# Retuning of the RWKV chunk-solve waits and moving small prep operations from GpSimd to VectorE

A Trainium2 kernel in Tile, reviewed for correctness before it was run.

## The reference

~~~python
import math
import jax, jax.numpy as jnp
from jax import lax
import numpy as np
D_MODEL = 2048
BATCH = 1
SEQ = 256
DEPTH = 1
DEC_BATCH = 8
DEC_SEQ = 1
PAST_LEN = 2048
PAGE_SIZE = 128
HEAD_DIM = 64
ATT_WIDTH = D_MODEL // 2
N_Q_HEADS = ATT_WIDTH // HEAD_DIM
N_KV_HEADS = 4
GQA_GROUP = N_Q_HEADS // N_KV_HEADS
KV_WIDTH = N_KV_HEADS * HEAD_DIM
RWKV_WIDTH = D_MODEL - ATT_WIDTH
RWKV_HEADS = RWKV_WIDTH // HEAD_DIM
WINDOW = 128
BLOCK = 128
N_BUCKETS = 32
MAX_DISTANCE = 128
DECAY_LORA = 64
AAA_LORA = 64
GATE_LORA = 128
D_FF = 5504
ATT_COLS = ATT_WIDTH + 2 * KV_WIDTH
SHIFT_COLS = 3 * RWKV_WIDTH + DECAY_LORA + AAA_LORA + GATE_LORA
IN_COLS = ATT_COLS + SHIFT_COLS
RMS_EPS = 1e-5
GN_EPS = 64e-5
FFN_RES = 0.5
kernel_name = "hymba_swa_sink_rwkv7_macaron_step"
def rmsnorm(x, g):
    xf = x.astype(jnp.float32)
    y = xf * lax.rsqrt(jnp.mean(xf * xf, axis=-1, keepdims=True) + RMS_EPS)
    return (y * g.astype(jnp.float32)).astype(x.dtype)
def swiglu(x, wg, wu, wd):
    return (jax.nn.silu(x @ wg) * (x @ wu)) @ wd
def t5_bucket(dist):
    n = jnp.maximum(dist, 0)
    max_exact = N_BUCKETS // 2
    nf = jnp.maximum(n, 1).astype(jnp.float32)
    large = max_exact + (jnp.log(nf / max_exact) / math.log(MAX_DISTANCE / max_exact)
                         * (N_BUCKETS - max_exact)).astype(jnp.int32)
    large = jnp.minimum(large, N_BUCKETS - 1)
    return jnp.where(n < max_exact, n, large)
def sink_attention(q, k, v, dist, valid, rel_bias, sinks):
    bias = rel_bias.astype(jnp.float32)[t5_bucket(dist)]
    bias = jnp.transpose(bias, (2, 0, 1)).reshape(N_KV_HEADS, GQA_GROUP, *dist.shape)
    s = jnp.einsum('...qhgd,...khd->...hgqk', q, k).astype(jnp.float32) * (HEAD_DIM ** -0.5) + bias
    s = jnp.where(valid[..., None, None, :, :], s, -jnp.inf)
    sink = sinks.astype(jnp.float32).reshape(N_KV_HEADS, GQA_GROUP)[:, :, None, None]
    m = jnp.maximum(jnp.max(s, axis=-1, keepdims=True), sink)
    p = jnp.exp(s - m)
    denom = jnp.sum(p, axis=-1, keepdims=True) + jnp.exp(sink - m)
    return jnp.einsum('...hgqk,...khd->...qhgd', (p / denom).astype(v.dtype), v)
def swa_prompt(q, k, v, rel_bias, sinks):
    B, S = q.shape[:2]
    nb = S // BLOCK
    qb = q.reshape(B, nb, BLOCK, N_KV_HEADS, GQA_GROUP, HEAD_DIM)
    pad = ((0, 0), (BLOCK, 0), (0, 0), (0, 0))
    kp = jnp.pad(k, pad).reshape(B, nb + 1, BLOCK, N_KV_HEADS, HEAD_DIM)
    vp = jnp.pad(v, pad).reshape(B, nb + 1, BLOCK, N_KV_HEADS, HEAD_DIM)
    kc = jnp.concatenate([kp[:, :-1], kp[:, 1:]], axis=2)
    vc = jnp.concatenate([vp[:, :-1], vp[:, 1:]], axis=2)
    qi = jnp.arange(BLOCK)[:, None]
    kj = jnp.arange(2 * BLOCK)[None, :]
    dist = BLOCK + qi - kj
    blk = jnp.arange(nb)[:, None, None]
    valid = (dist >= 0) & (dist <= WINDOW) & ((blk > 0) | (kj >= BLOCK))
    o = sink_attention(qb, kc, vc, dist, valid, rel_bias, sinks)
    L = min(WINDOW, S)
    return o.reshape(B, S, ATT_WIDTH), k[:, S - L:], v[:, S - L:]
def swa_decode(q, k, v, k_buf, v_buf, rel_bias, sinks):
    B, T = q.shape[:2]
    L = k_buf.shape[1]
    kc = jnp.concatenate([k_buf.astype(k.dtype), k], axis=1)
    vc = jnp.concatenate([v_buf.astype(v.dtype), v], axis=1)
    qi = jnp.arange(T)[:, None]
    kj = jnp.arange(L + T)[None, :]
    dist = L + qi - kj
    valid = (dist >= 0) & (dist <= WINDOW)
    o = sink_attention(q.reshape(B, T, N_KV_HEADS, GQA_GROUP, HEAD_DIM), kc, vc, dist, valid, rel_bias, sinks)
    return o.reshape(B, T, ATT_WIDTH), kc[:, -L:], vc[:, -L:]
def wkv_scan(S0, r, logw, k, v, kk, a):
    xs = tuple(jnp.swapaxes(t, 0, 1) for t in (r, logw, k, v, kk, a))
    def step(S, inp):
        r_t, lw_t, k_t, v_t, kk_t, a_t = inp
        sa = jnp.einsum('bhij,bhj->bhi', S, -kk_t)
        S = (S * jnp.exp(lw_t)[:, :, None, :] + sa[..., None] * (kk_t * a_t)[:, :, None, :]
             + v_t[..., None] * k_t[:, :, None, :])
        return S, jnp.einsum('bhij,bhj->bhi', S, r_t)
    S, ys = lax.scan(step, S0.astype(jnp.float32), xs)
    return S, jnp.swapaxes(ys, 0, 1)
def rwkv_time_mix(proj, shift0, wkv0, mu, w0, w2, a0, a2, g2, k_k, k_a, r_k, ln_w, ln_b):
    f32 = jnp.float32
    B, T = proj.shape[:2]
    prev = jnp.concatenate([shift0[:, None].astype(proj.dtype), proj[:, :-1]], axis=1)
    xm = (proj + mu * (prev - proj)).astype(f32)
    o1, o2, o3 = RWKV_WIDTH, 2 * RWKV_WIDTH, 3 * RWKV_WIDTH
    o4, o5 = o3 + DECAY_LORA, o3 + DECAY_LORA + AAA_LORA
    r, k, v = xm[..., :o1], xm[..., o1:o2], xm[..., o2:o3]
    wl, al, gl = xm[..., o3:o4], xm[..., o4:o5], xm[..., o5:]
    w = -jax.nn.softplus(-(w0.astype(f32) + jnp.tanh(wl) @ w2.astype(f32))) - 0.5
    logw = -jnp.exp(w)
    a = jax.nn.sigmoid(a0.astype(f32) + al @ a2.astype(f32))
    g = jax.nn.sigmoid(gl) @ g2.astype(f32)
    kk = k * k_k.astype(f32)
    k = k * (1.0 + (a - 1.0) * k_a.astype(f32))
    hs = lambda t: t.reshape(B, T, RWKV_HEADS, HEAD_DIM)
    r, logw, k, v, kk, a = hs(r), hs(logw), hs(k), hs(v), hs(kk), hs(a)
    kk = kk / jnp.maximum(jnp.sqrt(jnp.sum(kk * kk, axis=-1, keepdims=True)), 1e-12)
    S, y = wkv_scan(wkv0, r, logw, k, v, kk, a)
    mean = jnp.mean(y, axis=-1, keepdims=True)
    var = jnp.mean((y - mean) ** 2, axis=-1, keepdims=True)
    yn = ((y - mean) * lax.rsqrt(var + GN_EPS)).reshape(B, T, RWKV_WIDTH) * ln_w.astype(f32) + ln_b.astype(f32)
    bonus = jnp.sum(r * k * r_k.astype(f32), axis=-1, keepdims=True) * v
    out = (yn + bonus.reshape(B, T, RWKV_WIDTH)) * g
    return out, proj[:, -1], S
def trunk_layer(x, attend, shift0, wkv0, lp):
    (n1, f1g, f1u, f1d, nm, w_in, sinks, mu, w0, w2, a0, a2, g2,
     k_k, k_a, r_k, ln_w, ln_b, w_out, n2, f2g, f2u, f2d) = lp
    B, T = x.shape[:2]
    x = x + FFN_RES * swiglu(rmsnorm(x, n1), f1g, f1u, f1d)
    h = rmsnorm(x, nm)
    proj = h @ w_in
    q = proj[..., :ATT_WIDTH].reshape(B, T, N_Q_HEADS, HEAD_DIM)
    k = proj[..., ATT_WIDTH:ATT_WIDTH + KV_WIDTH].reshape(B, T, N_KV_HEADS, HEAD_DIM)
    v = proj[..., ATT_WIDTH + KV_WIDTH:ATT_COLS].reshape(B, T, N_KV_HEADS, HEAD_DIM)
    o_att, k_buf, v_buf = attend(q, k, v, sinks)
    o_rwkv, shift, S = rwkv_time_mix(proj[..., ATT_COLS:], shift0, wkv0, mu, w0, w2, a0, a2, g2,
                                     k_k, k_a, r_k, ln_w, ln_b)
    mixed = jnp.concatenate([o_att, o_rwkv.astype(o_att.dtype)], axis=-1)
    x = x + mixed @ w_out
    x = x + FFN_RES * swiglu(rmsnorm(x, n2), f2g, f2u, f2d)
    return x, k_buf, v_buf, S, shift
def setup_inputs(seed: int = 0) -> dict:
    key = jax.random.key(seed)
    ks = jax.random.split(key, 32)
    f32 = jnp.float32
    nrm = lambda k, shape, s: s * jax.random.normal(k, shape, f32)
    L_win = min(WINDOW, PAST_LEN)
    ramp = (jnp.arange(RWKV_WIDTH, dtype=f32) / (RWKV_WIDTH - 1)) ** 0.85
    return {
        "x_prompt": nrm(ks[0], (BATCH, SEQ, D_MODEL), 1.0),
        "x_sample": nrm(ks[1], (DEC_BATCH, DEC_SEQ, D_MODEL), 1.0),
        "cache_k": nrm(ks[2], (DEPTH, DEC_BATCH, L_win, N_KV_HEADS, HEAD_DIM), 1.0),
        "cache_v": nrm(ks[3], (DEPTH, DEC_BATCH, L_win, N_KV_HEADS, HEAD_DIM), 1.0),
        "state_wkv": nrm(ks[4], (DEPTH, DEC_BATCH, RWKV_HEADS, HEAD_DIM, HEAD_DIM), 0.5),
        "state_shift": nrm(ks[5], (DEPTH, DEC_BATCH, SHIFT_COLS), 1.0),
        "rel_bias": nrm(ks[6], (N_BUCKETS, N_Q_HEADS), 0.5),
        "ffn1_norm": 1.0 + nrm(ks[7], (DEPTH, D_MODEL), 0.02),
        "ffn1_w_gate": nrm(ks[8], (DEPTH, D_MODEL, D_FF), D_MODEL ** -0.5),
        "ffn1_w_up": nrm(ks[9], (DEPTH, D_MODEL, D_FF), D_MODEL ** -0.5),
        "ffn1_w_down": nrm(ks[10], (DEPTH, D_FF, D_MODEL), D_FF ** -0.5),
        "mix_norm": 1.0 + nrm(ks[11], (DEPTH, D_MODEL), 0.02),
        "w_in": nrm(ks[12], (DEPTH, D_MODEL, IN_COLS), D_MODEL ** -0.5),
        "attn_sinks": nrm(ks[13], (DEPTH, N_Q_HEADS), 0.5),
        "shift_mu": jax.random.uniform(ks[14], (DEPTH, SHIFT_COLS), f32),
        "decay_w0": -6.0 + 5.0 * ramp[None, :] + nrm(ks[15], (DEPTH, RWKV_WIDTH), 0.05),
        "decay_w2": nrm(ks[16], (DEPTH, DECAY_LORA, RWKV_WIDTH), 0.1 * DECAY_LORA ** -0.5),
        "aaa_a0": nrm(ks[17], (DEPTH, RWKV_WIDTH), 0.1),
        "aaa_a2": nrm(ks[18], (DEPTH, AAA_LORA, RWKV_WIDTH), AAA_LORA ** -0.5),
        "gate_g2": nrm(ks[19], (DEPTH, GATE_LORA, RWKV_WIDTH), GATE_LORA ** -0.5),
        "key_k": 0.85 + nrm(ks[20], (DEPTH, RWKV_WIDTH), 0.02),
        "key_a": 1.0 + nrm(ks[21], (DEPTH, RWKV_WIDTH), 0.02),
        "bonus_r_k": nrm(ks[22], (DEPTH, RWKV_HEADS, HEAD_DIM), 0.1),
        "ln_x_w": 1.0 + nrm(ks[23], (DEPTH, RWKV_WIDTH), 0.02),
        "ln_x_b": nrm(ks[24], (DEPTH, RWKV_WIDTH), 0.02),
        "w_out": nrm(ks[25], (DEPTH, D_MODEL, D_MODEL), D_MODEL ** -0.5),
        "ffn2_norm": 1.0 + nrm(ks[26], (DEPTH, D_MODEL), 0.02),
        "ffn2_w_gate": nrm(ks[27], (DEPTH, D_MODEL, D_FF), D_MODEL ** -0.5),
        "ffn2_w_up": nrm(ks[28], (DEPTH, D_MODEL, D_FF), D_MODEL ** -0.5),
        "ffn2_w_down": nrm(ks[29], (DEPTH, D_FF, D_MODEL), D_FF ** -0.5),
        "final_norm": 1.0 + nrm(ks[30], (D_MODEL,), 0.02),
    }
def reference(x_prompt, x_sample, cache_k, cache_v, state_wkv, state_shift, rel_bias,
              ffn1_norm, ffn1_w_gate, ffn1_w_up, ffn1_w_down, mix_norm, w_in, attn_sinks,
              shift_mu, decay_w0, decay_w2, aaa_a0, aaa_a2, gate_g2, key_k, key_a, bonus_r_k,
              ln_x_w, ln_x_b, w_out, ffn2_norm, ffn2_w_gate, ffn2_w_up, ffn2_w_down, final_norm):
    xp, xs = x_prompt, x_sample
    B = x_prompt.shape[0]
    kp_l, vp_l, sp_l, shp_l = [], [], [], []
    ks_l, vs_l, ss_l, shs_l = [], [], [], []
    for l in range(DEPTH):
        lp = (ffn1_norm[l], ffn1_w_gate[l], ffn1_w_up[l], ffn1_w_down[l], mix_norm[l], w_in[l],
              attn_sinks[l], shift_mu[l], decay_w0[l], decay_w2[l], aaa_a0[l], aaa_a2[l], gate_g2[l],
              key_k[l], key_a[l], bonus_r_k[l], ln_x_w[l], ln_x_b[l], w_out[l],
              ffn2_norm[l], ffn2_w_gate[l], ffn2_w_up[l], ffn2_w_down[l])
        shift0 = jnp.zeros((B, SHIFT_COLS), x_prompt.dtype)
        wkv0 = jnp.zeros((B, RWKV_HEADS, HEAD_DIM, HEAD_DIM), jnp.float32)
        xp, kp, vp, sp, shp = trunk_layer(
            xp, lambda q, k, v, s: swa_prompt(q, k, v, rel_bias, s), shift0, wkv0, lp)
        xs, kd, vd, sd, shd = trunk_layer(
            xs, lambda q, k, v, s, l=l: swa_decode(q, k, v, cache_k[l], cache_v[l], rel_bias, s),
            state_shift[l], state_wkv[l], lp)
        kp_l.append(kp); vp_l.append(vp); sp_l.append(sp); shp_l.append(shp)
        ks_l.append(kd); vs_l.append(vd); ss_l.append(sd); shs_l.append(shd)
    y_prompt = rmsnorm(xp, final_norm)
    y_sample = rmsnorm(xs, final_norm)
    new_k_prompt = jnp.stack(kp_l, 0)
    new_v_prompt = jnp.stack(vp_l, 0)
    new_wkv_prompt = jnp.stack(sp_l, 0)
    new_shift_prompt = jnp.stack(shp_l, 0)
    new_k_sample = jnp.stack(ks_l, 0)
    new_v_sample = jnp.stack(vs_l, 0)
    new_wkv_sample = jnp.stack(ss_l, 0)
    new_shift_sample = jnp.stack(shs_l, 0)
    return (y_prompt, y_sample, new_k_prompt, new_v_prompt, new_wkv_prompt, new_shift_prompt,
            new_k_sample, new_v_sample, new_wkv_sample, new_shift_sample)
_drawn_inputs = setup_inputs
def setup_inputs(seed=0):
    import zlib
    import numpy as np
    out = dict(_drawn_inputs(seed))
    spreads = {}
    factors = {'ffn1_norm': 4.411,
     'attn_sinks': 199.236,
     'decay_w2': 8.0,
     'key_k': 27.502,
     'ln_x_w': 39.762,
     'ln_x_b': 38.82,
     'ffn2_norm': 7.82,
     'final_norm': 20.67,
     'rel_bias': 24.164,
     'bonus_r_k': 3.372}
    for name, (base, spread) in spreads.items():
        noise = np.random.default_rng([zlib.crc32(name.encode()), seed]).standard_normal(out[name].shape)
        drawn = base * np.exp(spread * noise) if base else spread * noise
        out[name] = __import__('jax').numpy.asarray(drawn.astype(out[name].dtype))
    for name, factor in factors.items():
        out[name] = (out[name] * factor).astype(out[name].dtype)
    return out
~~~

## The kernel before

This version passed the check below.

Parts that the change does not touch are left out, as marked.

~~~python
import math
from contextlib import ExitStack, nullcontext
import numpy as np
import concourse.bass as bass
import concourse.tile as tile
from concourse import mybir
F32 = mybir.dt.float32
F32R = mybir.dt.float32r
AF = mybir.ActivationFunctionType
ALU = mybir.AluOpType
AX = mybir.AxisListType
P = 128
NP = 256
NB = 8
T = NP + NB
D = 2048
KD = 16
FF = 5504
NF = 43
NPAIR = 8
NSH = 26
NIN = 38
HALF = (slice(0, 64), slice(64, 128))
PARTS = [8, 7, 7, 7, 7, 7]
BATCH = [2, 2, 2, 2]
CH, NRAW, NHL = 4, 6, 4
NACC, NM = 3, 5
NS, NO, NY, NH, NT, NLD = 38, 8, 8, 40, 18, 6
NWARM = 14
NGM, NKR, NUV, NTT, NBT = 10, 5, 3, 2, 5
NSTEP = 2
DWAIT = (8, 8, 8, 8)
PW = (2, 1, 3, 2, 2)
ALPHA = math.exp(-0.5)
LKV = 26
SEQ = [('b', 0), ('b', 1), ('b', 2), ('b', 3), ('kv', 0), ('kv', 1), ('kv', 2), ('kv', 3), ('q', 0), ('q', 1), ('q', 2), ('q', 3), ('q', 4), ('q', 5), ('q', 6), ('q', 7)]
NSO = (12, 13)
PASS = [[0,1,2,3],[8,9,10,11,4,5],[6,7,12,13,14,15]]
VG1, VGM, VG2, VGF = 0, 16, 32, 48
VMU, VKK, VKA, VA0, VRK, VLW, VLB, VSK, VSD = 64, 90, 98, 106, 114, 122, 130, 138, 154
NVEC = 156
CID, CBO, CCM, CTR, CMK = 0, 128, 256, 384, 512
def body(tc, I, O):
    nc = tc.nc
    V, A, G, TE, SP = nc.vector, nc.scalar, nc.gpsimd, nc.tensor, nc.sync
    cnt = [0]
    def uid(s):
        cnt[0] += 1
        return f"{s}{cnt[0]}"
    def tt(e, out, a, b, op):
        return e.tensor_tensor(out=out, in0=a, in1=b, op=op)
    def stt(out, a, s, b, op0, op1):
        return V.scalar_tensor_tensor(out=out, in0=a, scalar=s, in1=b, op0=op0, op1=op1)
    def ts(e, out, a, s1, op0, s2=None, op1=None):
        k = {} if op1 is None else dict(op1=op1)
        e.tensor_scalar(out=out, in0=a, scalar1=s1, scalar2=s2, op0=op0, **k)
    def act(out, in_, f, **k):
        return A.activation(out=out, in_=in_, func=f, **k)
    def bc(ap, shape):
        return ap.broadcast_to(list(shape))
    def mm(out, lhsT, rhs, start=True, stop=True, **k):
        TE.matmul(out, lhsT, rhs, start=start, stop=stop, **k)
    tasks = []
    def tick(hold=()):
        for g in list(tasks):
            if g not in hold and next(g, tasks) is tasks:
                tasks.remove(g)
    def drain(only, hold=()):
        while any(g in only for g in tasks):
            tick(hold)
    def spawn(g):
        tasks.append(g)
        return g
    def pause(n):
        for _ in range(n):
            yield
    with ExitStack() as ctx:
        cp = ctx.enter_context(tc.tile_pool(name="cp", bufs=1))
        sp = ctx.enter_context(tc.tile_pool(name="sp", bufs=1))
        wp = ctx.enter_context(tc.tile_pool(name="wp", bufs=1))
        pp = ctx.enter_context(tc.tile_pool(name="pp", bufs=1, space=bass.MemoryType.PSUM))
        dp = ctx.enter_context(tc.tile_pool(name="dp", bufs=1, space=bass.MemoryType.DRAM))
        cur = [None]
        def slot(shape=(P, T), dt=F32, tag="s"):
            return sp.tile(list(shape), dt, tag=tag, bufs={"s": NS, "o": NO, "y": NY}[tag], name=uid(tag))
        def tmp(shape=(P, T), dt=F32):
            pool, n = cur[0]
            return pool.tile(list(shape), dt, tag="t", bufs=n, name=uid("t"))
        def acc():
            return pp.tile([P, 512], F32, tag="acc", bufs=NACC, name=uid("acc"))
        def mp():
            return pp.tile([P, 512], F32, tag="m", bufs=NM, name=uid("m"))
        def chunk(src, n, e, ahead=True):
            w = n * P
            with tc.high_priority() if ahead else nullcontext():
                raw = wp.tile([P, CH * P], F32, tag="raw", bufs=NRAW, name=uid("raw"))
                hi = wp.tile([P, CH * P], F32R, tag="hi", bufs=NHL, name=uid("hi"))
                lo = wp.tile([P, CH * P], F32R, tag="lo", bufs=NHL, name=uid("lo"))
                SP.dma_start(raw[:, :w], src)
                A.copy(hi[:, :w], raw[:, :w])
                tt(e, lo[:, :w], raw[:, :w], hi[:, :w].bitcast(F32), ALU.subtract)
            return hi, lo
        def gemm(ps, src, xs, step=None, rng=None, ahead=True):
            n = len(xs)
            for k0 in range(0, n, CH):
                k1 = min(n, k0 + CH)
                if rng and k0 not in rng:
                    continue
                hi, lo = chunk(src[:, k0 * P:k1 * P], k1 - k0, V, ahead)
                for k in range(k0, k1):
                    xh, xl = xs[k]
                    c = slice((k - k0) * P, (k - k0 + 1) * P)
                    mm(ps[:, :T], hi[:, c], xh, k == 0, False)
                    mm(ps[:, :T], hi[:, c], xl, False, False)
                    mm(ps[:, :T], lo[:, c], xh, False, k == n - 1)
                if step:
                    step()
        vec = cp.tile([P, NVEC], F32, name="vec")
        C = cp.tile([P, 640], F32, name="C")
        ss = cp.tile([P, NSH, NB], F32, name="ss")
        ones = cp.tile([P, P], F32, name="ones")
        G.memset(ones, 1.0)
        eps = cp.tile([P, 2], F32, name="eps")
        G.memset(eps[:, 0:1], 1e-5)
        G.memset(eps[:, 1:2], 64e-5)
        act(eps[:, 0:1], eps[:, 0:1], AF.Copy)
        warm = mp()
        for _ in range(NWARM):
            mm(warm[:, :P], ones, ones)
        def vc(i):
            return vec[:, i:i + 1]
        class Norm:
            def __init__(self, col, most=2):
                self.col, self.most, self.xs, self.sums = col, most, [], [[], []]
            def split(self, x, pin=False, tag="s"):
                g = vc(self.col + len(self.xs))
                hi, lo = slot(dt=F32R, tag=tag), slot(dt=F32R, tag=tag)
                keep = tc.keep_in_program_order if pin else lambda i: i
                keep(act(hi, x, AF.Copy, scale=g))
                keep(stt(lo, x, g, hi.bitcast(F32), ALU.mult, ALU.subtract))
                self.xs.append((hi, lo))
            def square(self, x, e=0, pin=False):
                sq = slot(tag="o")
                keep = tc.keep_in_program_order if pin else lambda i: i
                if e:
                    keep(tt(V, sq, x, x, ALU.mult))
                else:
                    keep(act(sq, x, AF.Square))
                self.sums[e].append(sq)
                if len(self.sums[e]) == self.most:
                    a, b, *c = self.sums[e]
                    keep(tt((G, V)[e], b, b, a, ALU.add))
                    self.sums[e] = [b, *c]
            def rstd(self, r):
                ps = mp()
                p = self.sums[0] + self.sums[1]
                for i, q in enumerate(p):
                    mm(ps[:, :T], ones, q, i == 0, i == len(p) - 1)
                act(r, ps[:, :T], AF.Sqrt, scale=1.0 / D, bias=eps[:, 0:1])
                V.reciprocal(r, r)
                return r
        def early(pi):
            keep = tc.keep_in_program_order
            if pi == 1:
                keep(A.dma_start(C, I["cst"]))
                keep(A.dma_start(ss, I["shs"]))
        copies = [(n, c, b) for n, c in (("ks", "ck"), ("vs", "cv")) for b in range(NB)]
        def copy_one():
            n, c, b = copies.pop()
            tc.keep_in_program_order(A.dma_start(O[n][b, 0:127, :], I[c][b, 1:128, :]))
        def ffn(nrm, xr, gu, dn, nxt, load, begin=False, side=None):
            rstd = None
            f0 = 0
            for pi, nf in enumerate(PARTS):
# ... lines 175 to 179 left out
                if first:
# ... lines 181 to 184 left out
                    for k0 in range(0, KD, CH):
                        xs = nrm.xs + [None] * (KD - len(nrm.xs))
                        for i, ps in enumerate(banks):
                            gemm(ps, gu[i // 2, i % 2], xs, rng=(k0,), ahead=False)
                            if i >= len(banks) - CH and k0 + CH < KD:
# ... lines 190 to 195 left out
                for f in range(f0 + n0 if first else f0, f0 + nf):
# ... lines 197 to 217 left out
                    for j, pg, pu in now:
                        E = V if last else G
# ... lines 220 to 225 left out
                        tt(E, u, u, s, ALU.mult)
                        hi, lo = tmp(dt=F32R), tmp(dt=F32R)
                        A.copy(hi, u)
                        tt(E, lo, u, hi.bitcast(F32), ALU.subtract)
                        hs[j - f0] = (hi, lo)
                if pi == len(PARTS) - 1:
                    nrm.xs = None
                for o in range(KD):
                    ps = acc()
                    gemm(ps, dn[o, :, f0 * P:(f0 + nf) * P], hs)
                    stt(xr[o], ps[:, :T], 0.5, xr[o], ALU.mult, ALU.add)
                    if pi == len(PARTS) - 1:
                        nxt(o)
                f0 += nf
        def first_ffn(n2):
            n1 = Norm(VG1)
            xr = []
            A.dma_start(vec, I["vec"])
            def load(k0):
                n1.split(xr[k0], k0 >= CH)
            def nxt(o):
                n2.split(xr[o])
                n2.square(xr[o])
                A.dma_start(xsp[o], xr[o])
            with tc.tile_pool(name="f1", bufs=1) as fp:
                cur[0] = (fp, NH)
                for q in range(4):
                    xg = fp.tile([P, 4, T], F32, tag="x", bufs=4, name=uid("x"))
                    for j in ((0, 1), (1, 2), (2, 4)) if q == 0 else ((0, 4),):
                        A.dma_start(xg[:, j[0]:j[1]], I["xT"][:, q * 4 + j[0]:q * 4 + j[1], :])
                    xr += [xg[:, j] for j in range(4)]
                ffn(n1, xr, I["gu1"], I["dn1"], nxt, load, True)
        def dec_state(fp, XD):
            XR = fp.tile([P, 5, 64], F32, name="XR")
            ps = mp()
            for i in range(5):
                for h in range(2):
                    r = HALF[h]
                    mm(ps[r, i * 64:i * 64 + 64], XD[r, i, :, :], C[r, CID:CID + P][:, r])
            A.copy(XR, ps[:, :320].rearrange("p (c t) -> p c t", c=5))
            yield
            n = 4
            keep = tc.keep_in_program_order
            shp = (P, n, 64)
            def bj(i):
                return bc(XR[:, i:i + 1, :], shp)
            for k in range(64 // n):
                r = slice(k * n, k * n + n)
                S, t1, t2 = (fp.tile(list(shp), F32, tag="sd", bufs=9, name=uid("sd")) for _ in range(3))
                SP.dma_start(S, I["st"][:, r, :])
                yield
                keep(tt(V, t1, bc(XR[:, 3, r].unsqueeze(2), shp), bj(4), ALU.mult))
                keep(tt(V, S, S, bj(1), ALU.mult))
                keep(tt(V, t2, bc(XR[:, 0, r].unsqueeze(2), shp), bj(2), ALU.mult))
                keep(tt(V, S, S, t2, ALU.subtract))
                keep(tt(V, S, S, t1, ALU.add))
                yield
                SP.dma_start(O["wkvs"][:, r, :], S)
        def mixing(n2, n3, XD):
            with tc.tile_pool(name="mx", bufs=1) as mx:
                cur[0] = (mx, NT)
                return mixing_body(mx, n2, n3, XD)
        def mixing_body(mx, n2, n3, XD):
            def fix(shape, name):
                return mx.tile(list(shape), F32, name=name)
            def ring(shape, tag, bufs):
                return mx.tile(list(shape), F32, tag=tag, bufs=bufs, name=uid(tag))
            def load(src, shape):
                t = ring(shape, "ld", NLD)
                SP.dma_start(t, src)
                return t
            ident, bo, cm = C[:, CID:CID + P], C[:, CBO:CBO + P], C[:, CCM:CCM + P]
            tri, msk = C[:, CTR:CTR + P], C[:, CMK:CMK + P]
            shc = fix((P, NSH, NB + 1), "shc")
            wc = fix((P, NPAIR, 4), "wc")
            tw = fix((65, T), "tw")
            G.memset(tw[64:65, :], 1.0)
            rs = fix((P, T), "rs")
            PJ = [fix((P, 268), f"pj{i}") for i in range(3)]
            for pj in PJ:
                G.memset(pj[:, 0:1], 0.0)
            nmu = fix((P, NSH), "nmu")
            mu = vec[:, VMU:VMU + NSH]
            ts(V, nmu, mu, -1.0, ALU.mult, 1.0, ALU.add)
            tt(V, ss, ss, bc(mu.unsqueeze(2), (P, NSH, NB)), ALU.mult)
            nbat = len(BATCH)
            scr = [dp.tile([BATCH[b] * 16, 1024], F32, tag=f"sa{b}", name=f"sa{b}") for b in range(nbat)]
            scr2 = [dp.tile([BATCH[b] * 16, 1024], F32, tag=f"sb{b}", name=f"sb{b}") for b in range(nbat)]
            mixed = [None] * 16
            have = [False]
            def win(t):
                ps = acc()
                gemm(ps, I["win"][t], n2.xs, tick)
                if not have[0]:
                    n2.rstd(rs)
                    have[0] = True
                return ps
            def shifted(t, d):
                ps = win(t)
                pj = PJ[t % 3]
                with tc.high_priority():
                    tt(V, pj[:, 1:1 + T], ps[:, :T], rs, ALU.mult)
                G.tensor_copy(shc[:, t, :], pj[:, NP:NP + NB + 1])
                act(d[:, :NP], pj[:, 0:NP], AF.Copy, scale=vc(VMU + t))
                A.copy(d[:, NP:], ss[:, t, :])
                stt(d, pj[:, 1:1 + T], nmu[:, t:t + 1], d, ALU.mult, ALU.add)
                return d
            la, sgl = fix((P, T), "la"), fix((P, T), "sgl")
            class Batch:
                pass
            def c4(x):
                return x[:, :NP].rearrange("p (c t) -> p c t", c=4)
            def prep(p, bt, k, xrr, xk, xv):
                lw = load(I["lw"][p], (P, 256))
                zp = mp()
                for tb in range(2):
                    mm(zp[:, tb * P:(tb + 1) * P], tw[0:65, tb * P:(tb + 1) * P], lw[0:65, 0:P])
                mm(zp[:, 256:264], lw[0:65, 0:P], tw[0:65, NP:T])
                ap = mp()
                mm(ap[:, :T], lw[:, P:2 * P], la)
                sg, a = tmp(), tmp()
                act(sg, zp[:, :T], AF.Sigmoid)
                act(a, ap[:, :T], AF.Sigmoid, bias=vc(VA0 + p))
                kk, b = tmp(), tmp()
                act(kk, xk, AF.Copy, scale=vc(VKK + p))
                act(b, kk, AF.Square)
                yield from pause(PW[0])
                nps = mp()
                mm(nps[:, :T], bo, b)
                cps = mp()
                for tb in range(2):
                    mm(cps[:, tb * P:(tb + 1) * P], sg[:, tb * P:(tb + 1) * P], tri)
                V.reciprocal(b, nps[:, :T])
                cv = cps[:, :NP].rearrange("p (c t) -> p c t", c=4)
                W, Wi = tmp((P, 4, 65)), tmp((P, 4, 64))
                G.memset(W[:, :, 0:1], 1.0)
                act(W[:, :, 1:65], cv, AF.Exp, scale=-ALPHA)
                act(Wi, cv, AF.Exp, scale=ALPHA)
                tc.keep_in_program_order(act(XD[:, 1, p, :], sg[:, NP:T], AF.Exp, scale=-ALPHA))
                G.tensor_copy(wc[:, p, :], W[:, :, 64])
                yield from pause(PW[1])
                rk = tmp((P, T + 2 * NB))
                stt(b, b, 1e24, kk, ALU.min, ALU.mult)
                tt(V, b, b, a, ALU.mult)
                ts(V, a, a, 1.0, ALU.subtract, vc(VKA + p), ALU.mult)
                kx = a
                stt(kx, a, 1.0, xk, ALU.add, ALU.mult)
                stt(rk[:, :T], xrr, vc(VRK + p), kx, ALU.mult, ALU.mult)
                yield
                BK, KR = ring((P, 4, 3, 64), "bk", 2), ring((P, 3, 4, 64), "kr", NKR)
                bt.KR[k] = KR
                stt(KR[:, 0], c4(kk), -1.0, W[:, :, 0:64], ALU.mult, ALU.mult)
                tt(V, KR[:, 1], c4(xrr), W[:, :, 1:65], ALU.mult)
                s4 = (P, 4, 2, 64)
                tt(V, BK[:, :, 0:3:2, :], bc(c4(b).unsqueeze(2), s4), bc(Wi.unsqueeze(2), s4), ALU.mult)
                tt(V, BK[:, :, 1, :], c4(kx), Wi, ALU.mult)
                for i, src in ((6, kk), (2, b), (3, xv), (4, kx), (5, xrr)):
                    G.tensor_copy(XD[:, i, p, :], src[:, NP:T])
                dq = rk[:, T:].rearrange("p (s b) -> p s b", s=2)
                tt(G, XD[:, 7, p, :], XD[:, 1, p, :], XD[:, 5, p, :], ALU.mult)
                tt(G, dq, XD[:, 2:5:2, p, :], bc(XD[:, 5:6, p, :], (P, 2, NB)), ALU.mult)
                st = [load(I["sT"][p, :, 4 * i:4 * i + 4], (P, 4, 64)) for i in range(2)]
                vp = mp()
                for tb in range(2):
                    TE.transpose(vp[:, tb * P:(tb + 1) * P], xv[:, tb * P:(tb + 1) * P], ident)
                for e in range(2):
                    for h in range(2):
                        A.copy(bt.UV[HALF[1 - h], e:4:2, k, HALF[h]],
                               vp[HALF[e], :256].rearrange("p (c t) -> p c t", c=2)[:, :, HALF[h]])
                yield from pause(PW[2])
                bps = mp()
                mm(bps[:, :T + 2 * NB], bo, rk)
                bv = rk[:, :T]
                bt.bv[k] = bv
                tt(V, bv, bps[:, :T], xv, ALU.mult)
                dps = mp()
                for i in range(NB):
                    for h in range(2):
                        r = HALF[h]
                        mm(dps[r, 2 * i:2 * i + 2], st[i // 4][r, i % 4, :], XD[r, 6:8, p, i])
                dv = dps[:, 0:16].rearrange("p (b s) -> p s b", s=2)
                A.copy(XD[:, 0, p, :], dv[:, 0])
                tt(V, dq, bps[:, T:T + 2 * NB].rearrange("p (s b) -> p s b", s=2), XD[:, 0:4:3, p, :], ALU.mult)
                tt(V, dq[:, 0], dv[:, 1], dq[:, 0], ALU.subtract)
                tt(V, XD[:, 7, p, :], dq[:, 0], dq[:, 1], ALU.add)
                yield
                gps = [mp(), mp()]
                for c in range(4):
                    for h in range(2):
                        r = HALF[h]
                        mm(gps[h][:, c * P:(c + 1) * P], BK[r, c, h:h + 2, :], KR[r, 0:2, c, :])
                for h in range(2):
                    gm = ring((P, 4, P), "gm", NGM)
                    bt.Gm[k][h] = gm
                    tt(V, gm, gps[h].rearrange("p (c t) -> p c t", c=4), bc(msk.unsqueeze(1), (P, 4, P)), ALU.mult)
                    for blk in range(2):
                        x = blk * 32
                        SP.dma_start(
                            scr[bt.i].rearrange("(h b k c) (s t) -> h b k s c t", h=2, b=2, c=4, s=32)[h, blk, k],
                            gm[h * 64 + x:h * 64 + x + 32, :, x:x + 32])
                    yield
                kp = mp()
                for tb in range(2):
                    TE.transpose(kp[:, tb * P:(tb + 1) * P], KR[:, 0, 2 * tb:2 * tb + 2, :], ident)
                for e in range(2):
                    for h in range(2):
                        A.copy(KR[HALF[h], 0, e:4:2, :],
                               kp[HALF[e], :256].rearrange("p (c t) -> p c t", c=2)[:, :, HALF[h]])
                gv = mp()
                for c in range(4):
                    for h in range(2):
                        r, o = HALF[h], HALF[1 - h]
                        mm(gv[r, c * 64:c * 64 + 64], bt.Gm[k][h][o, c, 0:64], bt.UV[o, c, k, r])
                A.copy(KR[:, 2], gv[:, :256].rearrange("p (c t) -> p c t", c=4))
                bp = mp()
                for c in range(4):
                    TE.transpose(bp[:, c * P:(c + 1) * P], BK[:, c, 0:2, :], ident)
                bp = bp.rearrange("p (c t) -> p c t", c=4)
                BT = ring((P, 4, P), "BT", NBT)
                A.copy(BT[:, :, HALF[0]], bp[:, :, HALF[0]])
                for h in range(2):
                    A.copy(BT[HALF[h], :, HALF[1]], bp[HALF[1 - h], :, HALF[1]])
                bt.BT[k] = BT
                yield
                bt.left -= 1
            def newbatch(i):
                bt = Batch()
                n = BATCH[i]
                bt.i, bt.n, bt.left, bt.p0 = i, n, n, sum(BATCH[:i])
                bt.KR, bt.bv = [None] * n, [None] * n
                bt.Gm = [[None, None] for _ in range(n)]
                bt.BT = [None] * n
                bt.UV = ring((P, 4, n, P), "uv", NUV)
                return bt
            def chain(bt):
                n = bt.n
                while bt.left:
                    yield
                nr = n * 16
                ng = P // nr
                if ng == 3:
                    ng = 2
                nj = 32 // ng
                X = ring((ng * nr, 32, 32), "X", 1)
                Y = ring((ng * nr, nj, 32), "Xt", 1)
                for g in range(ng):
                    SP.dma_start(X[g * nr:(g + 1) * nr], scr[bt.i].rearrange("r (s t) -> r s t", s=32))
                    SP.dma_start(Y[g * nr:(g + 1) * nr],
                                 scr[bt.i].rearrange("r (j g t) -> g r j t", g=ng, t=32)[g])
                TT = ring((P, n * 4, 64), "TT", NTT)
                for h in range(2):
                    G.memset(TT[h * 64 + 32:h * 64 + 64, :, 0:32], 0.0)
                yield from pause(DWAIT[bt.i])
                for s in range(1, 31):
                    m, w = -(-s // ng), 31 - s
                    t = ring((ng * nr, m, w), "st", 2)
                    shp = (ng * nr, m, w)
                    tt(G, t, bc(X[:, s:s + 1, s + 1:], shp), bc(Y[:, :m, s:s + 1], shp), ALU.mult)
                    tt(G, Y[:, :m, s + 1:], Y[:, :m, s + 1:], t, ALU.add)
                    if s % NSTEP == 0:
                        yield
                for g in range(ng):
                    d = Y[g * nr:(g + 1) * nr].rearrange("p j t -> p (j t)")
                    G.memset(d[:, g:nj * 32:32 + ng], 1.0)
                for g in range(ng):
                    SP.dma_start(scr2[bt.i].rearrange("r (j g t) -> g r j t", g=ng, t=32)[g], Y[g * nr:(g + 1) * nr])
                yield from pause(1)
                for h in range(2):
                    for blk in range(2):
                        x = h * 64 + blk * 32
                        SP.dma_start(TT[x:x + 32, :, blk * 32:blk * 32 + 32],
                                     scr2[bt.i].rearrange("(h b m) (s t) -> h b s m t", h=2, b=2, s=32)[h, blk])
                yield from pause(DWAIT[bt.i])
                TN = ring((P, n * 4, 32), "TN", 1)
                for h in range(2):
                    V.transpose(TN[h * 64:h * 64 + 32], TT[h * 64:h * 64 + 32, :, 0:32])
                yield
                ps = mp()
                for k in range(n):
                    for c in range(4):
                        for h in range(2):
                            j = k * 4 + c
                            mm(ps[h * 64 + 32:h * 64 + 64, j * 32:j * 32 + 32],
                               bt.Gm[k][h][h * 64:h * 64 + 32, c, 32:64], TN[h * 64:h * 64 + 32, j, :])
                zs = ring((P, n * 4, 32), "zs", 1)
                for h in range(2):
                    r = slice(h * 64 + 32, h * 64 + 64)
                    A.copy(zs[r], ps[r, :n * P].rearrange("p (c t) -> p c t", t=32))
                yield
                ps = mp()
                for j in range(4 * n):
                    for h in range(2):
                        r = slice(h * 64 + 32, h * 64 + 64)
                        mm(ps[h * 64:h * 64 + 32, j * 32:j * 32 + 32], zs[r, j, :], TT[r, j, 32:64])
                for h in range(2):
                    r = slice(h * 64, h * 64 + 32)
# ... lines 522 to 525 left out
                W, PT = ring((P, n, 3, 64), "W", 1), ring((P, n, 3, 64), "PT", 1)
                N = ring((P, n, 4, 64), "N", 1)
# ... lines 528 to 567 left out
                tt(V, N, pN[:, :n * 256].rearrange("p (k c t) -> p k c t", k=n, c=4),
                   bc(wc[:, bt.p0:bt.p0 + n, :].unsqueeze(3), (P, n, 4, 64)), ALU.mult)
                yield
                S = N[:, :, 0, :]
                for c in range(1, 4):
# ... lines 573 to 587 left out
                    S = Sn
                    yield
                for k in range(n):
                    A.copy(Ys[k][:, :NP], pY[:, k * NP:(k + 1) * NP])
                    A.copy(Ys[k][:, NP:T], XD[:, 7, bt.p0 + k, :])
                for k in range(n):
                    A.dma_start(O["wkvp"][bt.p0 + k], S[:, k])
# ... lines 595 to 623 left out
            def kvtask(w, p, x):
                A.dma_start(O[("kp", "vp")[w]][p], x[:, P:NP])
                yield
                tp = mp()
                TE.transpose(tp[0:8, 256:384], x[:, NP:T], ident)
                if w:
                    for tb in range(2):
# ... lines 631 to 651 left out
            def attend(t, q):
# ... lines 653 to 657 left out
                for h in range(2):
                    r = HALF[h]
                    mm(spp[h][:, 0:256], q[r, P:NP], kT[p][r, 0:NP])
                for h in range(2):
                    r = HALF[h]
                    mm(spp[h][:, 256:384], q[r, 0:P], kT[p][r, 0:P])
                for h, sps in enumerate(spp):
                    head = (2 * p + h) * 4 + t % 4
                    s1, s0 = tmp((P, 256)), tmp((P, P))
# ... lines 667 to 688 left out
                for h in range(2):
                    mm(op[HALF[h], P:256], Vt[p][:, 1, HALF[h]], pt[h][1], False, True)
                A.copy(q[:, :NP], op[:, :NP])
                mixed[8 + t] = q
            vnd = dp.tile([NB, 256], F32, tag="vnd", name="vnd")
            dk, dv, db, vr, qb = ([None] * 2 for _ in range(5))
            def dec_load(p, after):
                while any(g in tasks for g in after):
                    yield
                dk[p], dv[p] = ring((P, NB, P), "uv", NUV), ring((P, NB, P), "uv", NUV)
                dm = ring((P, 3, 256), "bk", 2)
                qb[p], vr[p], db[p] = (dm[:, i] for i in range(3))
                qb[p] = qb[p].rearrange("p (b x) -> p b x", b=NB)
                vr[p] = vr[p].rearrange("p (s x) -> p s x", s=2)
                db[p] = db[p][:, 0:129]
# ... lines 704 to 706 left out
                G.memset(qb[p], 0.0)
                src = vnd.rearrange("(s g) d -> g s d", s=2)
                for g in range(4):
                    SP.dma_start(vr[p][g * 32:g * 32 + 32],
                                 bc(src[g:g + 1, :, p * P:(p + 1) * P], (32, 2, P)))
            def dec_attend(p, qs):
                while dk[p] is None:
                    yield
                for i, q in enumerate(qs):
                    for h in range(2):
                        G.tensor_copy(qb[p][HALF[h], :, h * 4 + i], q[HALF[h], NP:T])
                yield
                yield
                sps = mp()
                for b in range(NB):
                    g, x = b % 4 * 32, b // 4 * 129
                    mm(sps[g:g + 32, x:x + P], qb[p][:, b], dk[p][:, b])
                for b in range(NB):
                    g, x = b % 4 * 32, b // 4 * 129 + P
                    mm(sps[g:g + 32, x:x + 1], qb[p][:, b], kT[p][:, NP + b:NP + b + 1])
                dm = ring((P, 768), "bk", 2)
                s = dm[:, 0:258].rearrange("p (s x) -> p s x", s=2)
# ... lines 729 to 742 left out
                op = mp()
                for b in range(NB):
                    g, j = b % 4 * 32, b // 4
                    mm(op[g:g + 32, j * P:(j + 1) * P], pt[:, j, g:g + 32], dv[p][:, b])
# ... lines 747 to 751 left out
                for j in range(2):
                    TE.transpose(tq[:, j * P:(j + 1) * P], oa[:, j], ident)
                tv = tq[:, :2 * P].rearrange("p (b x) -> p x b", b=NB)
                for h in range(2):
                    A.copy(od[HALF[h]], tv[HALF[h], h * 4:h * 4 + 4, :])
                for i, q in enumerate(qs):
                    G.tensor_copy(q[:, NP:T], od[:, i])
            shifted(0, la)
            act(tw[0:64, :], la[0:64, :], AF.Tanh)
# ... lines 761 to 807 left out
            k0 = 0
            for pi, ks in enumerate(PASS):
                now = need(ks)
                drain(now, [g for g in tasks if g not in now])
# ... lines 812 to 825 left out
        def second_ffn(n3, xr, XD):
# ... lines 827 to 830 left out
            with tc.tile_pool(name="f2", bufs=1) as fp:
                cur[0] = (fp, NH)
                ys = [fp.tile([P, 4, T], F32, tag="y", bufs=4, name=uid("y")) for _ in range(4)]
                rt = fp.tile([88, 8], F32, name="rt")
                def nxt(o):
# ... lines 836 to 838 left out
                    act(ys[o // 4][:, o % 4], xr[o], AF.Copy, scale=vc(VGF + o))
                side = dec_state(fp, XD)
                ffn(n3, xr, I["gu2"], I["dn2"], nxt, load, False, side)
                assert next(side, side) is side
# ... lines 843 to 853 left out
                for j in range(3):
                    mm(rp[:, j * 88:j * 88 + 88], bc(rt[:, j:j + 1], (88, P)), C[0:88, CID:CID + 88])
                for i, (o, n) in enumerate(((0, 1), (1, 1), (2, 2), (4, 4), (8, 4), (12, 2), (14, 2))):
                    y = ys[o // 4][:, o % 4:o % 4 + n]
                    tt(V, y, y, bc(rp[:, :T].unsqueeze(1), (P, n, T)), ALU.mult)
                    (SP, A)[i % 2].dma_start(O["yT"][:, o:o + n, :], y)
        xsp = [dp.tile([P, T], F32, tag=f"xsp{o}", name=f"xsp{o}") for o in range(KD)]
        n2, n3 = Norm(VGM), Norm(VG2)
        first_ffn(n2)
        with tc.tile_pool(name="dx", bufs=1) as dx:
            XD = dx.tile([P, 8, NPAIR, NB], F32, name="XD")
            second_ffn(n3, mixing(n2, n3, XD), XD)
OUTS = dict(yT=(P, KD, T), kp=(2, P, P), vp=(2, P, P), ks=(NB, P, 256), vs=(NB, P, 256),
            wkvp=(NPAIR, P, 64), wkvs=(P, 64, 64), sh=(P, NSH, NB + 1))
def _sources():
    att, o = 1536, []
# ... lines 870 to 884 left out
def layout(i):
# ... lines 886 to 907 left out
    a["cst"] = c(np.concatenate([np.eye(P), e64, np.eye(P) - e64 / 64, np.kron(np.eye(2), s <= t),
                                 np.concatenate([m, m], 0)], 1).astype(f4))
    a["shs"] = c(i["state_shift"][0][:, sc].reshape(NB, NSH, P).transpose(2, 1, 0))
    lw = np.zeros((8, P, 256), f4)
    lw[:, :64, :P] = i["decay_w2"][0].reshape(64, 8, P).transpose(1, 0, 2)
# ... lines 913 to 922 left out
    ck, cv = i["cache_k"][0], i["cache_v"][0]
    a["ck"], a["cv"] = c(ck.reshape(NB, P, 256)), c(cv.reshape(NB, P, 256))
    a["kc"] = c(ck.reshape(NB, P, 2, P).transpose(2, 3, 0, 1))
    a["cw"] = c(cv.reshape(NB, P, 2, P).transpose(2, 1, 0, 3))
    a["sT"] = c(i["state_wkv"][0].reshape(NB, 8, 2, 64, 64).transpose(1, 2, 4, 0, 3).reshape(8, P, NB, 64))
    a["st"] = c(i["state_wkv"][0].reshape(NB, 8, 2, 64, 64).transpose(2, 1, 0, 3, 4).reshape(P, 64, 64))
    return a
def unlay(o):
    y = o["yT"].transpose(2, 1, 0).reshape(T, D)
    kv = lambda x: np.ascontiguousarray(x.reshape(2, 2, 64, P).transpose(3, 0, 1, 2)).reshape(1, 1, P, 4, 64)
    wp = o["wkvp"].reshape(16, 64, 64).transpose(0, 2, 1)[None, None]
    ws = o["wkvs"].reshape(2, 8, NB, 64, 64).transpose(2, 1, 0, 3, 4).reshape(1, NB, 16, 64, 64)
    sh = np.empty((9, NSH * P), np.float32)
    sh[:, _sources()[:NSH * P] - 1536] = o["sh"].transpose(2, 1, 0).reshape(9, NSH * P)
    c = np.ascontiguousarray
    return (c(y[None, :NP]), c(y[NP:, None]), kv(o["kp"]), kv(o["vp"]), c(wp), c(sh[None, None, 0]),
            c(o["ks"].reshape(1, NB, P, 4, 64)), c(o["vs"].reshape(1, NB, P, 4, 64)), c(ws), c(sh[None, 1:]))
def kernel(**inputs):
    import concourse.bacc as bacc
# ... lines 942 to 944 left out
    I = {k: nc.dram_tensor("in_" + k, v.shape, mybir.dt.from_np(v.dtype), kind="ExternalInput").ap()
         for k, v in arrays.items()}
    O = {k: nc.dram_tensor("out_" + k, s, F32, kind="ExternalOutput").ap() for k, s in OUTS.items()}
# ... lines 948 to 952 left out
~~~

## The change

The triangular solve of each RWKV batch runs on GpSimd, so the change takes small jobs off that engine: the ones column of `W` and the decode products `XD[:, 7]` and `dq` move to VectorE. The decode products now read `b`, `kx` and `xrr` directly, so they need not wait for the GpSimd copies into `XD`. `DWAIT` grows from 8 to 13 task ticks for every batch, so that the DRAM round trips of the chain are more likely to have landed before the dependent work is issued.

~~~diff
--- before.py
+++ after.py
@@ -28,9 +28,9 @@
 NS, NO, NY, NH, NT, NLD = 38, 8, 8, 40, 18, 6
 NWARM = 14
 NGM, NKR, NUV, NTT, NBT = 10, 5, 3, 2, 5
 NSTEP = 2
-DWAIT = (8, 8, 8, 8)
+DWAIT = (13, 13, 13, 13)
 PW = (2, 1, 3, 2, 2)
 ALPHA = math.exp(-0.5)
 LKV = 26
 SEQ = [('b', 0), ('b', 1), ('b', 2), ('b', 3), ('kv', 0), ('kv', 1), ('kv', 2), ('kv', 3), ('q', 0), ('q', 1), ('q', 2), ('q', 3), ('q', 4), ('q', 5), ('q', 6), ('q', 7)]
@@ -357,9 +357,9 @@
                     mm(cps[:, tb * P:(tb + 1) * P], sg[:, tb * P:(tb + 1) * P], tri)
                 V.reciprocal(b, nps[:, :T])
                 cv = cps[:, :NP].rearrange("p (c t) -> p c t", c=4)
                 W, Wi = tmp((P, 4, 65)), tmp((P, 4, 64))
-                G.memset(W[:, :, 0:1], 1.0)
+                V.memset(W[:, :, 0:1], 1.0)
                 act(W[:, :, 1:65], cv, AF.Exp, scale=-ALPHA)
                 act(Wi, cv, AF.Exp, scale=ALPHA)
                 tc.keep_in_program_order(act(XD[:, 1, p, :], sg[:, NP:T], AF.Exp, scale=-ALPHA))
                 G.tensor_copy(wc[:, p, :], W[:, :, 64])
@@ -381,10 +381,11 @@
                 tt(V, BK[:, :, 1, :], c4(kx), Wi, ALU.mult)
                 for i, src in ((6, kk), (2, b), (3, xv), (4, kx), (5, xrr)):
                     G.tensor_copy(XD[:, i, p, :], src[:, NP:T])
                 dq = rk[:, T:].rearrange("p (s b) -> p s b", s=2)
-                tt(G, XD[:, 7, p, :], XD[:, 1, p, :], XD[:, 5, p, :], ALU.mult)
-                tt(G, dq, XD[:, 2:5:2, p, :], bc(XD[:, 5:6, p, :], (P, 2, NB)), ALU.mult)
+                tt(V, XD[:, 7, p, :], XD[:, 1, p, :], xrr[:, NP:T], ALU.mult)
+                for i, src in enumerate((b, kx)):
+                    tt(V, dq[:, i], src[:, NP:T], xrr[:, NP:T], ALU.mult)
                 st = [load(I["sT"][p, :, 4 * i:4 * i + 4], (P, 4, 64)) for i in range(2)]
                 vp = mp()
                 for tb in range(2):
                     TE.transpose(vp[:, tb * P:(tb + 1) * P], xv[:, tb * P:(tb + 1) * P], ident)
~~~

## The check

The check is the build for the chip, then a run in the instruction-level simulator with its race detector on. The run must end, and the outputs must be finite and agree with the reference within bounds. The ways it can end:

A. it passes
B. a data race: two accesses to the same memory (SBUF, PSUM or DRAM) that nothing orders, a PSUM bank conflict among them
C. a semaphore race: a wait that different increments can meet, or an increment or clear that is not ordered with a wait and can change what the wait sees
D. deadlock or hang: instructions wait on each other for ever, whether the build finds the cycle, the simulator stops, or the run times out
E. NaN or inf turns up in an output or on the way
F. wrong values: finite, but they differ from the reference by more than the check allows
G. a read of memory that was never written or still holds another tile's data, or an access out of bounds
H. the build refuses the kernel: no space, an operand or instruction that the hardware rules do not allow, or a check of the builder such as low-precision accumulation
I. the chip stops the program with an error

## The review, before the run

**Arithmetic of the moved operations.** `XD[:, 5, p]` is a copy of `xrr[:, NP:T]`, and `XD[:, 2:5:2, p]` holds copies of `b` and `kx`. The new loop forms the same two products in the same order, `dq[:, 0]` and `dq[:, 1]`. Each is `(P, 8)` and all operands start at partition 0. Safe.

**Uninitialised reads.** `mm(bps[:, :T + 2 * NB], bo, rk)` reads 280 columns. `rk[:, :T]` and both halves of `dq` are written first. `W[:, :, 0:1]` is still set before `KR[:, 0]` reads it. Safe.

**Ordering.** `XD[:, 1]` comes from ScalarE and is read by VectorE. `XD[:, 7]` is read by TensorE into `dps` before VectorE overwrites it. The tracked accesses order all of these, and each `scr`/`scr2` has its own tag per batch. No race or hand-made semaphore appears.

**Space.** No tile shape or buffer count changes. The moved memset keeps `W`'s place in tag `t`.

**Slots against the longer wait.** `DWAIT` changes when later chain work is emitted, and therefore the first-write order inside each tag. One `win` gives four ticks, so a pair of three wins takes 12. Let `s` be the first tick of pair 1's `prep`, with pair `p` starting at `s + 12(p-1)`.

- Within a `prep`, `KR` is first written at offset 4, `gps` at 8, the second `gm` at 9 and `gv` at 10. `bt.left` falls at 11.
- Chain 0 therefore starts near `s+11`. It waits D ticks, yields 15 times in the solve (`NSTEP = 2`), waits 1, then waits D again. `TN` falls at `s+27+2D`, the first `ps` one tick later, and the second `ps` at `s+29+2D`.
- With D = 8 the second `ps` is at `s+45`. With D = 13 it is at `s+55`.

**X and Y (one buffer each).** With D = 13, `X` is used for about 28 ticks against a batch period of 24. The load of the next `X` is emitted before the old one's last reads. That alone only stalls, because ready chain work can overtake it.

**KR (`NKR = 5`), the least trusted place.** Pair 5 needs the sixth `KR`, so it must wait for pair 0's `KR` to be released by chain 0. Pair 5 emits that write at `s+52` and emits `gps` at `s+56`.

The `gps` matmuls read the new `KR`, and their PSUM tiles have tag `m`. Chain 0's later PSUM tiles have the same tag and must follow `gps` in first-write order. If chain 0 still needs an `m` tile after `s+56` to finish reading `KR(0)`, a cycle closes. `gps` waits for `KR(5)`, `KR(5)` waits for the release of `KR(0)`, that release waits for a chain 0 matmul, and the matmul's tile waits behind `gps`.

At D = 8 there are 11 ticks between the second `ps` and `gps`. At D = 13 there is one. After the second `ps` the chain still has to form the solved values, `W`, `PT` and `N`, about 40 hidden lines in the yield-separated style seen around them. `KR` holds the inputs of that stage.

**Gm (`NGM = 10`).** The same pattern applies one step later. Pair 5's `gm` needs pair 0's, and `gv` at `s+58` would block the `m` order. Here the slack is about three ticks.

**UV, BT and TT.** `UV(3)` first matters to tag `m` at pair 6's `gv`, near `s+70`, which leaves room. `BT(5)` blocks only `bp`. `TT(2)` is requested near `s+59`, and its memset feeds no PSUM order by then.

**What could save it.** Hidden lines 761–807 might hold back `prep` until chain 0 is finished, or the hidden stage might read `KR` within one tick. Counts of five look chosen by timing rather than by an explicit gate. At D = 8 four would already fail, since pair 4's `gps` at `s+44` precedes the second `ps`.

Chances: A 0.36, B 0.01, C 0.01, D 0.57, E 0.01, F 0.01, G 0.01, H 0.02, I 0.00.

Forecast: D.

## The result

The version deadlocked.

~~~text
DeadlockException: Deadlock detected!
Tile kr2613_13113 (needed by I-13114, InstTensorScalarPtr from kernel.py::53) is waiting for a slot of tag 'kr' of pool 'mx' (bufs=5); all of that tag's slots are held by kr2219_11127, kr2289_11493, kr2361_11871, kr2441_12267, kr2533_12717.
Tile ld2818_14184 (needed by I-14185, InstDMACopy from kernel.py::295) is waiting for a slot of tag 'ld' of pool 'mx' (bufs=6); all of that tag's slots are held by ld2698_13605, ld2708_13645, ld2709_13647, ld2740_13793, ld2741_13795, ld2782_14036.
Tile TT2894_14620 (needed by I-14621, InstMemset from kernel.py::478) is waiting for a slot of tag 'TT' of pool 'mx' (bufs=2); all of that tag's slots are held by TT2494_12544, TT2687_13556.
Tile hi3342_16415 (needed by I-16418, InstTensorCopy from kernel.py::100) is waiting for a slot of tag 'hi' of pool 'wp' (bufs=4); all of that tag's slots are held by hi3303_16271, hi3309_16295, hi3324_16345, hi3337_16389.
Tile raw3387_16692 (needed by I-16695, InstDMACopy from kernel.py::99) is waiting for a slot of tag 'raw' of pool 'wp' (bufs=6); all of that tag's slots are held by raw3341_16414, raw3345_16434, raw3353_16465, raw3362_16513, raw3368_16558, raw3379_16607.
If the tiles on a line above must be live at the same time, raise bufs= for their tag or give some of them another tag.
  line 949, in kernel: with tile.TileContext(nc, schedule_with_timeline_sim=True) as tc:
~~~

## The repair

A later version passed the same check. Against the failing version:

~~~diff
--- before.py
+++ after.py
@@ -22,20 +22,20 @@
 NIN = 38
 HALF = (slice(0, 64), slice(64, 128))
 PARTS = [8, 7, 7, 7, 7, 7]
 BATCH = [2, 2, 2, 2]
 CH, NRAW, NHL = 4, 6, 4
 NACC, NM = 3, 5
 NS, NO, NY, NH, NT, NLD = 38, 8, 8, 40, 18, 6
 NWARM = 14
 NGM, NKR, NUV, NTT, NBT = 10, 5, 3, 2, 5
-NSTEP = 2
-DWAIT = (13, 13, 13, 13)
+NSTEP = 3
+DWAIT = (8, 13)
 PW = (2, 1, 3, 2, 2)
 ALPHA = math.exp(-0.5)
 LKV = 26
 SEQ = [('b', 0), ('b', 1), ('b', 2), ('b', 3), ('kv', 0), ('kv', 1), ('kv', 2), ('kv', 3), ('q', 0), ('q', 1), ('q', 2), ('q', 3), ('q', 4), ('q', 5), ('q', 6), ('q', 7)]
 NSO = (12, 13)
 PASS = [[0,1,2,3],[8,9,10,11,4,5],[6,7,12,13,14,15]]
 VG1, VGM, VG2, VGF = 0, 16, 32, 48
 VMU, VKK, VKA, VA0, VRK, VLW, VLB, VSK, VSD = 64, 90, 98, 106, 114, 122, 130, 138, 154
 NVEC = 156
@@ -470,19 +470,19 @@
                 X = ring((ng * nr, 32, 32), "X", 1)
                 Y = ring((ng * nr, nj, 32), "Xt", 1)
                 for g in range(ng):
                     SP.dma_start(X[g * nr:(g + 1) * nr], scr[bt.i].rearrange("r (s t) -> r s t", s=32))
                     SP.dma_start(Y[g * nr:(g + 1) * nr],
                                  scr[bt.i].rearrange("r (j g t) -> g r j t", g=ng, t=32)[g])
                 TT = ring((P, n * 4, 64), "TT", NTT)
                 for h in range(2):
                     G.memset(TT[h * 64 + 32:h * 64 + 64, :, 0:32], 0.0)
-                yield from pause(DWAIT[bt.i])
+                yield from pause(DWAIT[0])
                 for s in range(1, 31):
                     m, w = -(-s // ng), 31 - s
                     t = ring((ng * nr, m, w), "st", 2)
                     shp = (ng * nr, m, w)
                     tt(G, t, bc(X[:, s:s + 1, s + 1:], shp), bc(Y[:, :m, s:s + 1], shp), ALU.mult)
                     tt(G, Y[:, :m, s + 1:], Y[:, :m, s + 1:], t, ALU.add)
                     if s % NSTEP == 0:
                         yield
                 for g in range(ng):
@@ -490,19 +490,19 @@
                     G.memset(d[:, g:nj * 32:32 + ng], 1.0)
                 for g in range(ng):
                     SP.dma_start(scr2[bt.i].rearrange("r (j g t) -> g r j t", g=ng, t=32)[g], Y[g * nr:(g + 1) * nr])
                 yield from pause(1)
                 for h in range(2):
                     for blk in range(2):
                         x = h * 64 + blk * 32
                         SP.dma_start(TT[x:x + 32, :, blk * 32:blk * 32 + 32],
                                      scr2[bt.i].rearrange("(h b m) (s t) -> h b s m t", h=2, b=2, s=32)[h, blk])
-                yield from pause(DWAIT[bt.i])
+                yield from pause(DWAIT[1])
                 TN = ring((P, n * 4, 32), "TN", 1)
                 for h in range(2):
                     V.transpose(TN[h * 64:h * 64 + 32], TT[h * 64:h * 64 + 32, :, 0:32])
                 yield
                 ps = mp()
                 for k in range(n):
                     for c in range(4):
                         for h in range(2):
                             j = k * 4 + c
~~~

## Which parts matter

Each of these was run through the same check:

- only the part of the repair at lines 31 to 32 (from `NSTEP = 2`) of the failing version: was refused by the build ("IndexError: tuple index out of range /   line 318, in win: gemm(ps, I["win"][t], n2.xs, tick) /   line 117, in gemm: step()")
- only the part of the repair at lines 479 to 479 (from `yield from pause(DWAIT[bt.i])`) of the failing version: deadlocked, as before
- only the part of the repair at lines 499 to 499 (from `yield from pause(DWAIT[bt.i])`) of the failing version: deadlocked, as before
- the repair without its part at lines 31 to 32 (from `NSTEP = 2`) of the failing version: deadlocked, as before
- the repair without its part at lines 479 to 479 (from `yield from pause(DWAIT[bt.i])`) of the failing version: was refused by the build ("IndexError: tuple index out of range /   line 318, in win: gemm(ps, I["win"][t], n2.xs, tick) /   line 117, in gemm: step()")
- the repair without its part at lines 499 to 499 (from `yield from pause(DWAIT[bt.i])`) of the failing version: was refused by the build ("IndexError: tuple index out of range /   line 318, in win: gemm(ps, I["win"][t], n2.xs, tick) /   line 117, in gemm: step()")

## Why

**The fault.** `DWAIT = (13, 13, 13, 13)` moves the tail of chain 0 later in code order, past PSUM tiles of a pair that needs chain 0's `KR` slot. `NKR = 5` left too little room for that.

**Ticks.** Let `s` be the tick at which pair 1's `prep` starts, with pairs counted from 0 and 12 ticks apart. In `prep`, `KR` is first written at offset 4, `gps` at 8, and `bt.left` reaches zero at 11. Chain 0 starts near `s+11`. It then waits 13, yields 15 times (`NSTEP = 2`), waits 1 and waits 13. `TN` falls at `s+53` and the second `ps` at `s+55`. With 8 in both waits these were `s+43` and `s+45`.

**The names agree.** The gaps between the six `kr` names are 70, 72, 80, 92 and 80.
- A pair draws 27 names in `prep` and 39 in three `win` calls. Three result tiles, assumed because their line is left out, make 69.
- The remainders are 1, 3, 11, 23 and 11. Apart from a single extra in the first, third and fifth gaps (one `uv` per batch would fit), they are 0, 3, 10, 23 and 10.
- Those are nothing, then chain 0's `X`, `Xt` and `TT`, then ten of its `st`, then its other twenty plus chain 1's three, then ten `st` of chain 1.

So `kr2219` is pair 0 and `kr2613` is pair 5. `TT2494`, `TT2687` and `TT2894` belong to chains 1, 2 and 3.

**Code order.** Pair 5's `KR` write stands at `s+52`, chain 0's second `ps` at `s+55`, and pair 5's `gps` at `s+56`. Whatever chain 0 emits in later ticks comes after that; how much of it the left-out lines emit by `s+56` is not shown. No printed line of the chain reads `bt.KR`, so its reads lie in lines left out. `pN` and `pY` show that PSUM tiles are used there.

**The cycle.**
- The waiter, pair 5's `KR`, comes earlier in code than the chain 0 reads that would free pair 0's slot.
- Those reads appear to need `m` tiles drawn after pair 5's `gps`.
- Tiles of one tag are first written in code order, and `gps` cannot be written without pair 5's `KR`.

With `bufs=2`, chain 2 could hold a `TT` only if chain 0 had given its own back. Chain 0 therefore got through its second `ps` and stopped beyond it. The `ld`, `TT`, `hi` and `raw` lines of the message fit work queued behind this.

**The repair.** With `NSTEP = 3` and waits of 8 and 13, `TN` falls at 11+8+10+1+13, which is `s+43`. That is exactly the tick of the version that passed. The repair keeps the longer second wait and pays for it with a shorter first wait and five fewer yields.

The two index edits alone change no delay, since every entry is 13, and the runs with one or both of them deadlocked. They are needed because the two-entry tuple otherwise raises `IndexError`. The moves from GpSimd to VectorE remain in the passing version, and they add no tile and no tick; the longer waits without the moves were not run.

The repair removes the cycle from this schedule and does not silence the check. It adds no guard: `NKR` is still 5, and room again depends on tick counts.

**Not settled.** No run separates `NSTEP = 3` from the first wait of 8. The message names no `m` tile, so that edge of the cycle is inferred. Returning to `DWAIT = (8, 8, 8, 8)` with the engine moves kept, or raising `NKR`, was not run.

## On a chip

The build stops with `DeadlockException` on leaving `tile.TileContext`, so there is no program to load and no harm on a chip to observe. This rests on the tool message; nothing shown says what a chip would do with such an order.

## The review in hindsight

The review was right, in both the letter and the place. The step that decided it was laying the chain's yields against the pairs' ticks: "At D = 8 there are 11 ticks between the second `ps` and `gps`. At D = 13 there is one." The message then named the sixth `kr` tile as the waiter, with five held, as the review had worked out for `KR(5)` and `KR(0)`.

The cycle through the `m` order was reasoned without the lines in which the chain reads `KR`, and the review said so under "What could save it".

One remark left untested is "At D = 8 four would already fail". It depends on the same left-out lines and no run tests it. The review also did not say that shortening the solve's yields could pay for a longer wait, although its own formula, `s+27+2D`, has the 15 yields inside its 27. That is part of the trade the repair makes.

## What to carry to other kernels

When a software-pipelined kernel is emitted by ticking generators, a pause count changes code order as well as timing. After changing one, recompute for each shared tag the tick at which the next tile needs a slot and the tick at which the oldest holder's last reader is emitted. Then look for a second tag, such as a common PSUM tag, whose first-write order can place that reader behind the waiter. Here the runs fit total delay as the deciding number: 42 ticks from chain start to `TN` deadlocked, while 32 passed in two different divisions, one of them before the engine moves.
